# A change to a kernel

A Trainium2 kernel in raw Bass. Each change is traced through the code before it is run; then its result is given, and at the end why.

## The inputs

From the reference program:

~~~python
D_MODEL = 4096
BATCH = 1
SEQ = 256
DEPTH = 1
HEAD_DIM = 128
N_HEADS_A = D_MODEL // (2 * HEAD_DIM)
N_KV_A = N_HEADS_A // 4
GROUP_A = N_HEADS_A // N_KV_A
N_HEADS_B = D_MODEL // (2 * HEAD_DIM)
CMP_LEN = 32
CMP_STRIDE = 16
CMP_HIDDEN = 256
SEL_LEN = 64
TOP_N = 16
WIN = 512
DILATIONS = ((128, 1), (512, 4), (2048, 16))
BLK = 128
SEL_CHUNK = 32
ROPE_THETA = 10000.0
EPS = 1e-6
FORCE_BONUS = 1e4
NEG = -1e30
C_IN = (2 * N_HEADS_A * HEAD_DIM + 3 * N_HEADS_A + 6 * N_KV_A * HEAD_DIM
        + 4 * N_HEADS_B * HEAD_DIM)
kernel_name = "hymba_nsa_dilated_hybrid_block"
_drawn_inputs = setup_inputs
def setup_inputs(seed: int = 0) -> dict:
    key = jax.random.key(seed)
    ks = jax.random.split(key, 14)
    f32 = jnp.float32
    x = jax.random.normal(ks[0], (BATCH, SEQ, D_MODEL), f32)
    offset = jax.random.randint(ks[1], (BATCH, 1), 0, 1024, dtype=jnp.int32)
    positions = (offset + jnp.arange(SEQ, dtype=jnp.int32)[None, :]).astype(jnp.int32)
    pre_norm_w = 1.0 + 0.05 * jax.random.normal(ks[2], (DEPTH, D_MODEL), f32)
    post_norm_w = 1.0 + 0.05 * jax.random.normal(ks[3], (DEPTH, D_MODEL), f32)
    w_in = jax.random.normal(ks[4], (DEPTH, D_MODEL, C_IN), f32) * D_MODEL ** -0.5
    b_gate = 0.01 * jax.random.normal(ks[5], (DEPTH, 3 * N_HEADS_A), f32)
    cmp_pe_k = 0.1 * jax.random.normal(ks[6], (DEPTH, CMP_LEN, HEAD_DIM), f32)
    cmp_pe_v = 0.1 * jax.random.normal(ks[7], (DEPTH, CMP_LEN, HEAD_DIM), f32)
    cmp_wk1 = jax.random.normal(ks[8], (DEPTH, CMP_LEN * HEAD_DIM, CMP_HIDDEN), f32) * (CMP_LEN * HEAD_DIM) ** -0.5
    cmp_wk2 = jax.random.normal(ks[9], (DEPTH, CMP_HIDDEN, HEAD_DIM), f32) * CMP_HIDDEN ** -0.5
    cmp_wv1 = jax.random.normal(ks[10], (DEPTH, CMP_LEN * HEAD_DIM, CMP_HIDDEN), f32) * (CMP_LEN * HEAD_DIM) ** -0.5
    cmp_wv2 = jax.random.normal(ks[11], (DEPTH, CMP_HIDDEN, HEAD_DIM), f32) * CMP_HIDDEN ** -0.5
    mix_width = (N_HEADS_A + N_HEADS_B) * HEAD_DIM
    w_out = jax.random.normal(ks[12], (DEPTH, mix_width, D_MODEL), f32) * mix_width ** -0.5
    return {"x": x, "positions": positions, "pre_norm_w": pre_norm_w, "post_norm_w": post_norm_w,
            "w_in": w_in, "b_gate": b_gate, "cmp_pe_k": cmp_pe_k, "cmp_pe_v": cmp_pe_v,
            "cmp_wk1": cmp_wk1, "cmp_wk2": cmp_wk2, "cmp_wv1": cmp_wv1, "cmp_wv2": cmp_wv2,
            "w_out": w_out}
def setup_inputs(seed=0):
    import zlib
    import numpy as np
    out = dict(_drawn_inputs(seed))
    spreads = {}
    factors = {'b_gate': 25.285, 'cmp_pe_k': 4.866}
    for name, (base, spread) in spreads.items():
        noise = np.random.default_rng([zlib.crc32(name.encode()), seed]).standard_normal(out[name].shape)
        drawn = base * np.exp(spread * noise) if base else spread * noise
        out[name] = __import__('jax').numpy.asarray(drawn.astype(out[name].dtype))
    for name, factor in factors.items():
        out[name] = (out[name] * factor).astype(out[name].dtype)
    return out
~~~

## The kernel

This version passes the check below. Parts that the changes do not touch are left out, as marked.

~~~python
import math
from contextlib import ExitStack
import concourse.bass as bass
import numpy as np
from concourse import mybir
from concourse.alu_op_type import AluOpType as ALU
F32 = mybir.dt.float32
F32R = mybir.dt.float32r
I32 = mybir.dt.int32
ACT = mybir.ActivationFunctionType
AX = mybir.AxisListType
P = 128
D_MODEL, SEQ, HEAD = 4096, 256, 128
TILES = SEQ // P
KB = D_MODEL // P
PAIRS = KB // 2
NC = 512
GROUPS = 4
HPG = 4
N_HEADS = 16
N_GATE = 3 * N_HEADS
CMP_LEN, CMP_STRIDE, CMP_HIDDEN = 32, 16, 256
N_CMP = SEQ // CMP_STRIDE - 1
CMP_PAD = 16
ROW_STEP = 32
SCALE = HEAD ** -0.5
EPS = 1e-6
NEG = -1e30
ROPE_THETA = 10000.0
RAW_SLOTS, SPLIT_SLOTS, LEAD = 4, 4, 3
HELD = 6
WARM_UP = 9
_SIZES = [2048, 2048, N_GATE] + [512] * 6 + [2048] * 4
QA, ZA, GA, KC, VC, KSL, VSL, KW, VW, QB, KBC, VB, ZB = [sum(_SIZES[:i]) for i in range(13)]
C_KSL, C_VSL = 0, 1
C_KC, C_VC, C_VW = 2, 3, 4
C_KW, C_CMP, C_QA0 = 5, 6, 7
STARTERS = 2
C_A = 8
C_B = C_A + 2 * GROUPS - 1
C_OUT = C_B + 4 * GROUPS
N_OUT = D_MODEL // NC
FILL_KSL, FILL_HIDDEN, FILL_GATE, FILL_KW, FILL_KC, FILL_VC, FILL_A = 4, 6, 7, (8, 10), 9, 11, 12
FILLS_A, FILLS_FINAL = 11, 2
FILL_B = FILL_A + GROUPS * (FILLS_A + FILLS_FINAL) - FILLS_FINAL
FILLS_B = FILLS_FINAL + 2 + 2 + 3
FILL_LAST = FILL_B + GROUPS * FILLS_B
UNITS_A, UNITS_B = 7, 3
UNIT_B = GROUPS * UNITS_A
UNITS = [(0, 0, 4), (1, 0, 2), (1, 2, 2)]
XT_PIECES = [(0, 2), (2, 4)] + [(k, k + 4) for k in range(4, KB, 4)]
VECTOR_PIECES = [[(0, 1024), (1024, 2048), (2048, 3072), (3072, 3584), (3584, 4096)],
                 [(1536, 2048), (2048, 3072), (3072, 4096)]]
TENSOR_PIECES = [(0, 512), (512, 1024), (1024, 1536)]
TRANSFERS = sum(len(v) for v in VECTOR_PIECES) + len(TENSOR_PIECES)
MASK_COLS = 128 + 384 + 384
CONST_COLS = MASK_COLS + 2 * CMP_PAD + TILES + 64 + 2 * CMP_LEN + N_GATE + 1
def beside(n, j):
    return 2 * n + j
def build(nc, x, x_t, positions, norm_cols, consts, w_in, w1, w2, post_w, w_out, out):
    ctx = ExitStack()
    with ctx:
        at = [1152]
        def sb(name, shape, dt=F32, offset=None):
            size = 4 * math.prod(shape[1:])
            where = at[0] if offset is None else offset
            if offset is None:
                at[0] += (size + 31) // 32 * 32
            t = nc.alloc_sbuf_tensor_at(name, shape, dt, offset=where)
            return t, where
        x_parts, _ = sb("x_parts", [P, KB, 2, SEQ], F32R)
        x_hi, x_lo = x_parts[:, :, 0, :], x_parts[:, :, 1, :]
        mix_t, region = sb("mix_t", [P, KB, SEQ])
        xt_raw, _ = sb("xt_raw", [P, KB, SEQ], offset=region)
        flat, _ = sb("flat", [P, CMP_LEN, 2, 2, GROUPS * CMP_PAD], F32R, offset=region)
        y, _ = sb("y", [P, TILES, D_MODEL], offset=region)
        raw, _ = sb("raw", [P, RAW_SLOTS, 2, NC])
        w_parts, _ = sb("w_parts", [P, 2, SPLIT_SLOTS, 2, NC], F32R)
        w_hi, w_lo = w_parts[:, 0, :, :, :], w_parts[:, 1, :, :, :]
# ... lines 80 to 110 left out
        at[0] = vc_off + 4 * GROUPS * HPG * HEAD
# ... lines 112 to 127 left out
        norm_w, _ = sb("norm_w", [P, KB])
# ... lines 129 to 132 left out
        def const(width):
            nonlocal col
            col += width
            return cst[:, col - width:col]
        ident = const(P)
        causal, dilated = const(384), const(384)
# ... lines 139 to 144 left out
        def psum(name, shape):
            return ctx.enter_context(nc.psum_tensor(name, shape, F32))
        acc = psum("acc", [P, 2, TILES, NC])
        scores = psum("scores", [P, NC])
        trans = psum("trans", [P, NC])
        heads = psum("heads", [P, TILES, NC])
        sum_banks = [heads[:, 0, :], heads[:, 1, :], scores[:, :]]
        diag = rot[:, 0, 0:P]
        def sem(name):
            return ctx.enter_context(nc.semaphore(name))
        raw_landed = [sem(f"raw_landed{i}") for i in range(RAW_SLOTS)]
        norm_landed = sem("norm_landed")
        first_landed = sem("first_landed")
        first_hi = sem("first_hi")
        first_ready = sem("first_ready")
        zeros_ready = sem("zeros_ready")
        consts_landed = sem("consts_landed")
        masks_landed = sem("masks_landed")
        w2_landed = sem("w2_landed")
        xt_landed = [sem(f"xt_landed{i}") for i in range(len(XT_PIECES))]
        gate_landed = sem("gate_landed")
        xres_landed = sem("xres_landed")
        wpost_landed = [sem(f"wpost_landed{i}") for i in range(2)]
        hi_ready = sem("hi_ready")
        lo_ready = sem("lo_ready")
        weights_used = sem("weights_used")
        xhi_ready = sem("xhi_ready")
        x_ready = sem("x_ready")
        mixhi_ready = sem("mixhi_ready")
# ... lines 174 to 195 left out
        squares_done = sem("squares_done")
        squares_added = sem("squares_added")
# ... lines 198 to 226 left out
        block = ctx.enter_context(nc.Block())
        w_in_v = w_in.rearrange("(k p) c -> p k c", p=P)
        w1_v = w1.rearrange("(k p) c -> p k c", p=P)
        w_out_v = w_out.rearrange("(k p) c -> p k c", p=P)
        x_v = x.rearrange("(t p) d -> p t d", p=P)
        xt_v = x_t.rearrange("(k p) t -> p k t", p=P)
        out_v = out.rearrange("(t p) d -> p t d", p=P)
        def lag(v):
            return not isinstance(v, int) or v > 0
        def starter(n, j):
            return STARTERS * n + j
        @block.sync
        def _(sp):
            def load_pair(src, c, n, col, width=NC):
                first = sp.snap(col) if not isinstance(col, int) else col
                if lag(16 * c + n - RAW_SLOTS + 1):
                    sp.wait_ge(lo_ready, 16 * c + (n - RAW_SLOTS + 1))
                sp.dma_start(raw[:, n % RAW_SLOTS, :, 0:width],
                             src[:, 2 * n:2 * n + 2, bass.ds(first, width)]
                             ).then_inc(raw_landed[n % RAW_SLOTS], 16)
            def load_chunk(src, c, col, width=NC, start=0):
                for n in range(start, PAIRS):
                    load_pair(src, c, n, col, width)
            sp.dma_start(raw[:, 0, 0, :], w_in_v[:, 0, KSL:KSL + NC]).then_inc(first_landed, 16)
            sp.dma_start(raw[:, 0, 1, :], w_in_v[:, 1, KSL:KSL + NC]).then_inc(raw_landed[0], 16)
            for n in range(PAIRS):
                for i, (a, b) in enumerate(XT_PIECES):
                    if i > 0 and 2 * n < a <= 2 * n + 2:
                        sp.dma_start(xt_raw[:, a:b, :], xt_v[:, a:b, :]).then_inc(xt_landed[i], 16)
                for j, first in enumerate((KSL, VSL)):
                    p = starter(n, j)
                    slot = p % RAW_SLOTS
                    if p == 0:
                        continue
                    if p >= RAW_SLOTS:
                        sp.wait_ge(lo_ready, p - RAW_SLOTS + 1)
                    sp.dma_start(raw[:, slot, :, :], w_in_v[:, 2 * n:2 * n + 2, first:first + NC]
                                 ).then_inc(raw_landed[slot], 16)
                if n == 3:
                    sp.dma_start(cst[:, MASK_COLS:], consts[:, MASK_COLS:]).then_inc(consts_landed, 16)
                    sp.dma_start(pos_i[:, :], positions).then_inc(consts_landed, 16)
            sp.dma_start(cst[:, 0:MASK_COLS], consts[:, 0:MASK_COLS]).then_inc(masks_landed, 16)
            sp.dma_start(gate_raw[:, :, :], w_in_v[:, :, GA:GA + N_GATE]).then_inc(gate_landed, 16)
            sp.dma_start(w2_sb[:, :, :, :], w2).then_inc(w2_landed, 16)
            load_chunk(w_in_v, C_KC, KC)
            load_chunk(w_in_v, C_VC, VC)
            load_chunk(w_in_v, C_VW, VW)
            for n in range(PAIRS):
                for j, (src, first) in enumerate(((w_in_v, KW), (w1_v, 0))):
                    at = 16 * C_KW + beside(n, j)
                    sp.wait_ge(lo_ready, at - RAW_SLOTS + 1)
                    sp.dma_start(raw[:, at % RAW_SLOTS, :, :], src[:, 2 * n:2 * n + 2, first:first + NC]
                                 ).then_inc(raw_landed[at % RAW_SLOTS], 16)
            load_chunk(w_in_v, C_QA0, QA)
            with sp.Fori(0, GROUPS - 1) as g:
                load_chunk(w_in_v, C_A + 2 * g, ZA + NC * g)
                load_chunk(w_in_v, C_A + 1 + 2 * g, QA + NC + NC * g)
            load_chunk(w_in_v, C_B - 1, ZA + NC * (GROUPS - 1))
            with sp.Fori(0, GROUPS) as g:
                load_chunk(w_in_v, C_B + 4 * g, QB + NC * g)
                load_chunk(w_in_v, C_B + 1 + 4 * g, KBC + NC * g)
                load_chunk(w_in_v, C_B + 2 + 4 * g, VB + NC * g)
# ... lines 289 to 294 left out
            def load_residual(col):
                first = sp.snap(col) if not isinstance(col, int) else col
                for t in range(TILES):
                    sp.dma_start(x_tok[:, t, bass.ds(first, NC)], x_v[:, t, bass.ds(first, NC)]
                                 ).then_inc(xres_landed, 16)
            def load_post(j, c, col):
                first = sp.snap(col)
                sp.wait_ge(acc0_free, c - 1)
                sp.wait_ge(acc1_free, c - 1)
                sp.dma_start(wpost[:, j, :], post_w[0:1, bass.ds(first, NC)].broadcast_to([P, NC])
                             ).then_inc(wpost_landed[j], 16)
# ... lines 306 to 321 left out
        def _(pool):
            for n in range(1, PAIRS):
                pool.wait_ge(squares_done, n + 1)
                if n > 1:
                    pool.wait_ge(squares_added, n - 1)
                nc.gpsimd.tensor_tensor(square_sum, square_sum, squares[n % 2], ALU.add).then_inc(squares_added, 1)
            pool.wait_ge(sumsq_done, 1)
            pool.wait_ge(x_ready, PAIRS)
            for part in range(2):
                pad = flat[:, :, :, part, :].rearrange("p l v (h c) -> p (l v) h c", c=CMP_PAD)[
                    :, :, :, CMP_PAD - 1:CMP_PAD]
                nc.gpsimd.memset(pad.bitcast(F32), 0.0).then_inc(flat_zeroed, 1)
            def rope(src, t, chunk, tile_no):
                pool.wait_ge(acc0_free if t == 0 else acc1_free, chunk + 1)
                s4 = src[:, t, :].rearrange("p (h x d) -> p h x d", h=HPG, x=2)
                r4 = rot[:, t, :].rearrange("p (h x d) -> p h x d", h=HPG, x=2)
                m4 = rot_tmp[:, :].rearrange("p (h x d) -> p h x d", h=HPG, x=2)
                sin = trig[:, 0, t, :].unsqueeze(1).broadcast_to([P, HPG, 64])
                cos = trig[:, 1, t, :].unsqueeze(1).unsqueeze(1).broadcast_to([P, HPG, 2, 64])
                nc.gpsimd.tensor_tensor(r4, s4, cos, ALU.mult).then_inc(rope_muls, 1)
                nc.gpsimd.tensor_tensor(m4[:, :, 0, :], s4[:, :, 1, :], sin, ALU.mult).then_inc(rope_muls, 1)
                nc.gpsimd.tensor_tensor(m4[:, :, 1, :], s4[:, :, 0, :], sin, ALU.mult).then_inc(rope_muls, 1)
                pool.wait_ge(rope_muls, 3 * tile_no + 3)
                nc.gpsimd.tensor_tensor(r4[:, :, 0, :], r4[:, :, 0, :], m4[:, :, 0, :], ALU.subtract
                                        ).then_inc(rope_subs, 1)
                nc.gpsimd.tensor_tensor(r4[:, :, 1, :], r4[:, :, 1, :], m4[:, :, 1, :], ALU.add
                                        ).then_inc(rope_done, 1)
                pool.wait_ge(rope_subs, tile_no + 1)
                pool.wait_ge(rope_done, tile_no + 1)
            pool.wait_ge(trig_ready, 1)
            for t in range(TILES):
                rope(tok_b, t, C_KSL, t)
            nc.gpsimd.memset(rows_c[:, :, :, :], 0.0).then_inc(rows_zeroed, 1)
            pool.wait_ge(flat_step, 2 * 6)
            nc.gpsimd.memset(gelu_rows[:, :, :, :], 0.0).then_inc(rows_zeroed, 1)
            for t in range(TILES):
                rope(tok_a, t, C_KW, 2 + t)
            pool.wait_ge(tr_done, FILL_VC + 1)
            nc.gpsimd.memset(vc[:, :, :, :], 0.0).then_inc(vc_zeroed, 1)
            for t in range(TILES):
                rope(tok_a, t, C_QA0, 4 + t)
            with pool.Fori(0, GROUPS - 1) as g:
                for t in range(TILES):
                    rope(tok_a, t, C_A + 1 + 2 * g, 6 + t + 2 * g)
            with pool.Fori(0, GROUPS) as g:
                for j in range(2):
                    for t in range(TILES):
                        rope(tok_a, t, C_B + j + 4 * g, 12 + 2 * j + t + 4 * g)
        @block.tensor
        def _(pe):
            def gemm_pair(c, n, parity, width=NC, hi=x_hi, lo=x_lo, tiles=range(TILES), ready=None, wait_banks=True,
                          at=None, late=None):
                if n == 0 and wait_banks:
                    pe.wait_ge(acc0_free, c - 1)
                    pe.wait_ge(acc1_free, c - 1)
                at = 16 * c + n if at is None else at
                if at != 0:
                    if ready is not None:
                        pe.wait_ge(ready, n + 1)
                    pe.wait_ge(lo_ready, at + 1)
                s = (n if not isinstance(at, int) else at) % SPLIT_SLOTS
                for kk in range(2):
                    k = 2 * n + kk
                    if at == 0 and kk == 0:
                        pe.wait_ge(first_ready, 2)
                    if at == 0 and kk == 1:
                        pe.wait_ge(ready, 1)
                        pe.wait_ge(lo_ready, 1)
                    for t in tiles:
                        o = acc[:, parity, t, 0:width]
                        stat_hi, stat_lo = hi[:, k, t * P:(t + 1) * P], lo[:, k, t * P:(t + 1) * P]
                        mov_hi = w_hi[:, s, kk, 0:width] if late is None else late[:, 0, kk, :]
                        mov_lo = w_lo[:, s, kk, 0:width] if late is None else late[:, 1, kk, :]
                        nc.tensor.matmul(o, stat_hi, mov_hi, start=(k == 0), stop=False)
                        nc.tensor.matmul(o, stat_hi, mov_lo, start=False, stop=False)
                        last = nc.tensor.matmul(o, stat_lo, mov_hi,
                                                start=False, stop=(k == KB - 1))
                if tiles != (0,):
                    last.then_inc(weights_used, 1)
                elif n == PAIRS - 1:
                    last.then_inc(last_tile0, 1)
            def transpose4(src, fill):
                if fill is not None:
                    pe.wait_ge(tr_free, fill)
                for b in range(4):
                    last = nc.tensor.transpose(trans[:, b * P:(b + 1) * P], src[:, b * P:(b + 1) * P], ident)
                last.then_inc(tr_done, 1)
            def rotated(t, tile_no, fill):
                pe.wait_ge(rope_done, tile_no + 1)
                transpose4(rot[:, t, :], fill)
            def unit_scores(u, unit, q_t, keys, fills):
                t, h0, nh = UNITS[u]
                pe.wait_ge(tr_free, fills)
                pe.wait_ge(scores_free, unit)
                nk = P * (t + 1)
                for i in range(nh):
                    last = nc.tensor.matmul(scores[:, i * nk:(i + 1) * nk], q_t[:, h0 + i, t * P:(t + 1) * P],
                                            keys(h0 + i, nk), start=True, stop=True)
                last.then_inc(scores_done, 1)
            def unit_transpose(slot, unit, fill):
                pe.wait_ge(probs_ready, unit + 1)
                transpose4(probs[:, slot, :], fill)
            def unit_values(u, slot, values, fill, first, last_one):
                t, h0, nh = UNITS[u]
                pe.wait_ge(tr_free, fill + 1)
                for i in range(nh):
                    for b in range(t + 1):
                        blk = i * (t + 1) + b
                        last = nc.tensor.matmul(heads[:, t, (h0 + i) * P:(h0 + i + 1) * P],
                                                probs_t[:, slot % 2, blk * P:(blk + 1) * P], values(h0 + i, b),
                                                start=(first and blk == 0), stop=(last_one and b == t),
                                                skip_group_check=True)
                return last
            def attention_a(n, c, g, fill, unit, tiles_rotated):
                if n in (1, 2):
                    t = n - 1
                    pe.wait_ge(acc0_free if t == 0 else acc1_free, c)
                    transpose4(tok_a[:, t, :], fill + t)
                if n == 3:
# ... lines 441 to 489 left out
            def final(n, fill, tiles_mixed):
                if n in (6, 10):
                    t = (n - 6) // 4
                    pe.wait_ge(mix_ready, tiles_mixed + t + 1)
                    transpose4(mixed[:, t, :], fill + t)
# ... lines 495 to 497 left out
            for n in range(PAIRS):
                for j in range(STARTERS):
                    if starter(n, j) == STARTERS * PAIRS - 2:
# ... lines 501 to 506 left out
                        last.then_inc(sumsq_done, 1)
                    gemm_pair(j, n, 1 - j, ready=x_ready, wait_banks=False, at=starter(n, j))
            pe.wait_ge(masks_landed, 16)
            for n in range(PAIRS):
                gemm_pair(C_KC, n, 1)
            for c, parity in ((C_VC, 0), (C_VW, 1)):
                for n in range(PAIRS):
                    if n in (1, 2):
                        fill = 2 * (c - C_VC) + n - 1
                        pe.wait_ge(acc0_free if n == 1 else acc1_free, c)
                        transpose4(tok_a[:, n - 1, :], fill if fill else None)
                    gemm_pair(c, n, parity)
            pe.wait_ge(flat_step, 2 * 6)
            pe.wait_ge(gatew_step, 2)
            for n in range(PAIRS):
# ... lines 522 to 532 left out
                at = 16 * C_KW + beside(n, 1)
                pe.wait_ge(lo_ready, at + 1)
                for k in (2 * n, 2 * n + 1):
                    for v in range(2):
# ... lines 537 to 583 left out
            def attention_a_chunk(c, g, fill, unit, tiles_rotated):
                for n in range(PAIRS):
                    attention_a(n, c, g, fill, unit, tiles_rotated)
                    gemm_pair(c, n, 1)
# ... lines 588 to 607 left out
            for n in range(PAIRS):
                final(n, FILL_LAST, 4 * GROUPS - 2)
                gemm_pair(C_OUT, n, 0, ready=mix_ready_pairs)
            for i in range((N_OUT - 2) // 2):
                for j in range(2):
# ... lines 613 to 616 left out
            for t in range(TILES):
                for n in range(PAIRS - HELD, PAIRS):
                    gemm_pair(C_OUT + N_OUT - 1, n, 1, tiles=(t,), late=held.get(n))
            pe.wait_ge(xres_landed, 16 * TILES * N_OUT)
            for (c, end), bank in zip(TENSOR_PIECES, sum_banks):
                nc.tensor.matmul(bank, ident, x_tok[:, 1, c:end], start=True, stop=False)
            pe.wait_ge(y_scaled, len(TENSOR_PIECES))
            pe.wait_ge(diag_ready, 1)
            for (c, end), bank in zip(TENSOR_PIECES, sum_banks):
                nc.tensor.matmul(bank, diag, y[:, 1, c:end], start=False, stop=True).then_inc(y_summed, 1)
        @block.scalar
        def _(act):
            a, b = XT_PIECES[0]
            act.dma_start(xt_raw[:, a:b, :], xt_v[:, a:b, :]).then_inc(xt_landed[0], 16)
            act.dma_start(norm_w[:, :], norm_cols).then_inc(norm_landed, 16)
            act.wait_ge(zeros_ready, 2)
            nc.scalar.activation(stat[:, 6, :], stat[:, 5, :], ACT.Copy)
            act.wait_ge(norm_landed, 16)
            def split(c, n, width=NC):
                act.wait_ge(raw_landed[n % RAW_SLOTS], 16 * (PAIRS // RAW_SLOTS * c + n // RAW_SLOTS + 1))
                if lag(16 * c + n - SPLIT_SLOTS + 1):
                    act.wait_ge(weights_used, 16 * c + (n - SPLIT_SLOTS + 1))
                nc.scalar.activation(w_hi[:, n % SPLIT_SLOTS, :, 0:width], raw[:, n % RAW_SLOTS, :, 0:width],
                                     ACT.Copy).then_inc(hi_ready, 1)
            def evacuate(c, parity, dst, scale):
                act.wait_ge(weights_used, PAIRS * (c + 1))
                nc.scalar.activation(dst, acc[:, parity, 0, :], ACT.Copy, scale=scale).then_inc(acc0_free, 1)
            def take_fill(fill, dst, src=None, scale=1.0):
                act.wait_ge(tr_done, fill + 1)
                src = trans[:, :].rearrange("p (h t) -> p h t", h=HPG) if src is None else src
                nc.scalar.activation(dst, src, ACT.Copy, scale=scale).then_inc(tr_free, 1)
            def exp_unit(u, slot, unit):
                t, h0, nh = UNITS[u]
                nk = P * (t + 1)
                act.wait_ge(max_ready, unit + 1)
                for i in range(nh):
                    p = probs[:, slot, i * nk:(i + 1) * nk]
                    last = nc.scalar.activation(p, p, ACT.Exp, bias=negmax[:, slot, i:i + 1],
                                                accum_out=den[:, slot, i:i + 1])
                last.then_inc(exp_done, 1)
            def exp_z(t, c, tile_no):
                act.wait_ge(acc0_free if t == 0 else acc1_free, c)
                nc.scalar.activation(mixed[:, t, :], tok_b[:, t, :], ACT.Exp, scale=-1.0).then_inc(ez_ready, 1)
            r0, rq0 = scl[:, 0, 0:1], scl[:, 1, 0:1]
            def square_pair(n):
                if n == 0:
                    out = square_sum
                else:
                    out = squares[n % 2]
                    if n > 2:
                        act.wait_ge(squares_added, n - 2)
                nc.scalar.activation(out, xt_raw[:, 2 * n:2 * n + 2, :], ACT.Square).then_inc(squares_done, 1)
            def x_block(n):
                for k in (2 * n, 2 * n + 1):
                    if k == 1:
                        act.wait_ge(first_landed, 16)
                        nc.scalar.activation(w_hi[:, 0, 0, :], raw[:, 0, 0, :], ACT.Copy).then_inc(first_hi, 1)
                    act.wait_ge(xt_landed[[i for i, (a, b) in enumerate(XT_PIECES) if a <= k < b][0]], 16)
                    nc.scalar.activation(x_hi[:, k, :], xt_raw[:, k, :], ACT.Copy, scale=norm_w[:, k:k + 1]
                                         ).then_inc(xhi_ready, 1)
            for p in range(STARTERS * PAIRS + LEAD):
                n = p // STARTERS
                if p == STARTERS * PAIRS + LEAD - 1:
                    act.wait_ge(stats_ready, 1)
                    act.wait_ge(weights_used, STARTERS * PAIRS - 1)
                    nc.scalar.activation(tok_b[:, 0, :], acc[:, 1, 0, :], ACT.Copy, scale=r0).then_inc(acc0_free, 1)
                if n < PAIRS and p % STARTERS == 0:
                    x_block(n)
                    if n >= 2:
                        square_pair(n)
                if p == 0:
                    act.wait_ge(raw_landed[0], 16)
                    nc.scalar.activation(w_hi[:, 0, 1, :], raw[:, 0, 1, :], ACT.Copy).then_inc(hi_ready, 1)
                else:
                    split(0, p)
                if n < 2 and p % STARTERS == 1:
                    square_pair(n)
                if p == STARTERS * PAIRS:
                    act.wait_ge(angles_ready, 1)
                    nc.scalar.activation(trig[:, :, :, :], trig[:, :, :, :], ACT.Sin).then_inc(trig_ready, 1)
                    act.wait_ge(var_ready, 1)
                    nc.scalar.activation(stat[:, 2, :], stat[:, 1, :], ACT.Sqrt).then_inc(root_done, 1)
            evacuate(C_VSL, 0, v_tok[:, 0, 0, :], r0)
            for n in range(LEAD, PAIRS + LEAD):
                split(C_KC, n)
            evacuate(C_KC, 1, tok_a[:, 0, :], r0)
            for n in range(LEAD, PAIRS + LEAD):
                split(C_VC, n)
            evacuate(C_VC, 0, tok_a[:, 0, :], r0)
            for n in range(LEAD, PAIRS + LEAD):
                split(C_VW, n)
                if n == LEAD + 1:
                    act.wait_ge(gate_landed, 16)
                    nc.scalar.activation(gate_w[:, :, 0:N_GATE], gate_raw[:, :, :], ACT.Copy).then_inc(gatew_step, 1)
            evacuate(C_VW, 1, v_tok[:, 1, 0, :], r0)
            for p in range(LEAD, 2 * PAIRS + LEAD):
# ... lines 713 to 715 left out
                if p == 2 * PAIRS + LEAD - 1:
                    act.wait_ge(weights_used, 16 * C_KW + beside(PAIRS - 1, 0) + 1)
                    nc.scalar.activation(tok_a[:, 0, :], acc[:, 0, 0, :], ACT.Copy, scale=r0).then_inc(acc0_free, 1)
                split(C_KW, p)
            for n in range(LEAD, PAIRS + LEAD):
# ... lines 721 to 762 left out
            def mixing_frame(c, tiles_mixed):
                evacuate(c - 1, 1, tok_b[:, 0, :], r0)
                for n in range(LEAD, PAIRS + LEAD):
                    split(c, n)
                    if n - LEAD in (0, 1):
                        exp_z(n - LEAD, c, tiles_mixed + n - LEAD)
                evacuate(c, 0, tok_a[:, 0, :], rq0)
# ... lines 770 to 793 left out
            def square(n, parity):
                act.wait_ge(weights_used, PAIRS * (C_OUT + n + 1))
                act.wait_ge(acc1_free, C_OUT + n)
                nc.scalar.activation(junk[:, :], acc[:, parity, 0, :], ACT.Square, accum_out=ssq[:, parity, 0:1]
                                     ).then_inc(y_square, 1)
                act.wait_ge(y_scaled, n + 1)
                act.wait_ge(y_square, n + 1)
                nc.scalar.activation(junk[:, :], acc[:, parity, 1, :], ACT.Square, accum_out=ssq[:, parity, 1:2]
                                     ).then_inc(acc1_free, 1)
            def mix_block(n):
                act.wait_ge(weights_used, PAIRS * (C_OUT - 1) + n + 1)
                act.wait_ge(tr_free, FILL_LAST + (2 if n >= PAIRS - 2 else 0))
                nc.scalar.activation(x_hi[:, 2 * n:2 * n + 2, :], mix_t[:, 2 * n:2 * n + 2, :], ACT.Copy
                                     ).then_inc(mixhi_ready, 1)
# ... lines 808 to 825 left out
            for n in (PAIRS - 2, PAIRS - 1):
                act.wait_ge(raw_landed[n % RAW_SLOTS], 16 * (PAIRS // RAW_SLOTS * (C_OUT + N_OUT - 1) + n // RAW_SLOTS + 1))
                nc.scalar.activation(held[n][:, 0, :, :], raw[:, n % RAW_SLOTS, :, :], ACT.Copy).then_inc(hi_ready, 1)
            act.wait_ge(acc1_free, C_OUT + N_OUT - 1)
            for t in range(TILES):
# ... lines 831 to 839 left out
                act.wait_ge(final_ready, 1 + t)
            nc.scalar.activation(diag, ident, ACT.Copy, scale=scl[:, 0, 1:2]).then_inc(diag_ready, 1)
            for j, ((c, end), bank) in enumerate(zip(TENSOR_PIECES, sum_banks)):
                act.wait_ge(y_summed, j + 1)
                nc.scalar.activation(y[:, 1, c:end], bank, ACT.Copy).then_inc(y_moved, 1)
                act.wait_ge(y_moved, j + 1)
                act.dma_start(out_v[:, 1, c:end], y[:, 1, c:end]).then_inc(out_done, 16)
        @block.vector
        def _(dve):
            V = nc.vector
            links = [0]
            def link(ins):
                links[0] += 1
                ins.then_inc(chain, 1)
                dve.wait_ge(chain, links[0])
            def split(c, n, width=NC):
                dve.wait_ge(hi_ready, 16 * c + n + 1)
                s = n % SPLIT_SLOTS
                V.tensor_tensor(w_lo[:, s, :, 0:width], raw[:, n % RAW_SLOTS, :, 0:width],
                                w_hi[:, s, :, 0:width].bitcast(F32), ALU.subtract).then_inc(lo_ready, 1)
            def evacuate(c, parity, dst, scale, t=1):
                dve.wait_ge(weights_used, PAIRS * (c + 1))
                V.tensor_scalar(dst, acc[:, parity, t, :], scale, None, ALU.mult
                                ).then_inc(acc0_free if t == 0 else acc1_free, 1)
            def take_fill(fill, dst):
                dve.wait_ge(tr_done, fill + 1)
                V.tensor_scalar(dst, trans[:, :].rearrange("p (h t) -> p h t", h=HPG), 1.0, None, ALU.mult
                                ).then_inc(tr_free, 1)
            def variance(sums, t=slice(0, TILES)):
                V.tensor_scalar(stat[:, 1, t], sums, 1.0 / D_MODEL, EPS, ALU.mult, ALU.add
                                ).then_inc(var_ready, 1)
            def inverse_rms(which, then, count=1, t=slice(0, TILES)):
                dve.wait_ge(root_done, which)
                link(V.reciprocal(stat[:, 3, t], stat[:, 2, t]))
                link(V.tensor_tensor(stat[:, 4, t], stat[:, 3, t], stat[:, 3, t], ALU.mult))
                link(V.scalar_tensor_tensor(stat[:, 4, t], stat[:, 4, t], -0.5, stat[:, 1, t], ALU.mult, ALU.mult))
                V.scalar_tensor_tensor(scl[:, 0, t], stat[:, 4, t], 1.5, stat[:, 3, t], ALU.add, ALU.mult
                                       ).then_inc(then, 1)
                dve.wait_ge(then, count)
            r = [scl[:, 0, t:t + 1] for t in range(TILES)]
            rq1 = scl[:, 1, 1:2]
            def first_rest(kk, ready):
                dve.wait_ge(ready, 1)
                return V.tensor_tensor(w_lo[:, 0, kk, :], raw[:, 0, kk, :], w_hi[:, 0, kk, :].bitcast(F32), ALU.subtract)
            def x_rest(n):
                for k in (2 * n, 2 * n + 1):
                    if k == 1:
                        last.then_inc(first_ready, 1)
                        first_rest(0, first_hi).then_inc(first_ready, 1)
                    dve.wait_ge(xhi_ready, k + 1)
                    last = V.scalar_tensor_tensor(x_lo[:, k, :], xt_raw[:, k, :], norm_w[:, k:k + 1],
                                                  x_hi[:, k, :].bitcast(F32), ALU.mult, ALU.subtract)
                last.then_inc(x_ready, 1)
            turn_parts, rest = [], 2 * math.pi
            for bits in (5, 14, 23):
                turn_parts.append(round(rest * 2 ** bits) / 2 ** bits)
                rest -= turn_parts[-1]
            turn_parts.append(rest)
            def angles(step):
                if step == 0:
                    link(V.tensor_copy(pos_f[:, :], pos_i[:, :]))
                if step in (1, 2):
                    for t in range(TILES):
                        link(V.tensor_scalar(trig[:, step - 1, t, :], inv_freq, pos_f[:, t:t + 1], None, ALU.mult))
                if step == 3:
# ... lines 905 to 907 left out
                if step == 4:
                    link(V.tensor_scalar(turns[:, :, :, :], turns[:, :, :, :], 1.5 * 2 ** 23, None, ALU.add))
                    link(V.tensor_scalar(turns[:, :, :, :], turns[:, :, :, :], 1.5 * 2 ** 23, None, ALU.subtract))
                if step in (5, 6, 7, 8):
                    link(V.scalar_tensor_tensor(trig[:, :, :, :], turns[:, :, :, :], -turn_parts[step - 5],
                                                trig[:, :, :, :], ALU.mult, ALU.add))
                if step == 9:
                    link(V.tensor_scalar(trig[:, 1, :, :], trig[:, 1, :, :], math.pi / 2, None, ALU.add))
                    V.tensor_scalar(trig[:, :, :, :], trig[:, :, :, :], 3.1415925, -3.1415925, ALU.min, ALU.max
                                    ).then_inc(angles_ready, 1)
            V.memset(hidden[:, :], 0.0).then_inc(zeros_ready, 1)
            V.memset(stat[:, 5, :], 0.0).then_inc(zeros_ready, 1)
            dve.wait_ge(norm_landed, 16)
            for p in range(STARTERS * PAIRS + LEAD):
                n = p // STARTERS
                if p == STARTERS * PAIRS + LEAD - 1:
                    dve.wait_ge(weights_used, STARTERS * PAIRS - 1)
                    V.tensor_scalar(tok_b[:, 1, :], acc[:, 1, 1, :], r[1], None, ALU.mult).then_inc(acc1_free, 1)
                if n < PAIRS and p % STARTERS == 0:
                    x_rest(n)
                if p == 0:
                    first_rest(1, hi_ready).then_inc(lo_ready, 1)
                else:
                    split(0, p)
                if p % STARTERS == 1:
                    if n == 6:
                        dve.wait_ge(consts_landed, 16 * 2)
                    angles(n - 6)
                if p == STARTERS * PAIRS:
                    dve.wait_ge(sumsq_done, 1)
                    variance(trans[:, 0:TILES])
                    inverse_rms(1, rms_ready)
                    V.tensor_scalar(scl[:, 1, :], scl[:, 0, :], SCALE, None, ALU.mult).then_inc(stats_ready, 1)
                    dve.wait_ge(stats_ready, 1)
            evacuate(C_VSL, 0, v_tok[:, 0, 1, :], r[1])
# ... lines 943 to 970 left out
            for n in range(LEAD, PAIRS + LEAD):
                split(C_VW, n)
                flat_rows(1, n - LEAD)
                if n - LEAD == 11:
                    dve.wait_ge(gatew_step, 1)
                    V.tensor_tensor(gate_w[:, :, N_GATE:2 * N_GATE], gate_raw[:, :, :],
                                    gate_w[:, :, 0:N_GATE].bitcast(F32), ALU.subtract).then_inc(gatew_step, 1)
                    V.tensor_tensor(fold[:, :], ident[:, 0:64], ident[:, 64:P], ALU.add).then_inc(halves_ready, 1)
            evacuate(C_VW, 1, v_tok[:, 1, 1, :], r[1])
# ... lines 980 to 985 left out
            for v in range(2):
                V.tensor_reduce(halves[:, v, :], acc[:, 1, v, :].rearrange("p (two c) -> p c two", two=2), AX.X, ALU.add
                                ).then_inc(acc0_free if v == 0 else acc1_free, 1)
            V.tensor_copy(gate_sum, scores[0:2 * N_GATE, 0:SEQ]).then_inc(gate_moved, 1)
            for n in range(LEAD, PAIRS + LEAD):
# ... lines 991 to 1030 left out
            evacuate(C_QA0, 0, tok_a[:, 1, :], rq1)
            def mask_unit(u, slot, unit, bias):
                t, h0, nh = UNITS[u]
                nk = P * (t + 1)
                b = (bias[:, 0:P] if t == 0 else bias[:, P:3 * P]).unsqueeze(1).broadcast_to([P, nh, nk])
                p = probs[:, slot, :].rearrange("p (h n) -> p h n", h=nh)
                dve.wait_ge(scores_done, unit + 1)
                V.tensor_tensor(p, scores[:, :].rearrange("p (h n) -> p h n", h=nh), b, ALU.add
                                ).then_inc(scores_free, 1)
                dve.wait_ge(scores_free, unit + 1)
                V.tensor_reduce(negmax[:, slot, 0:nh], p, AX.X, ALU.max, negate=True).then_inc(max_ready, 1)
            def normalise_unit(u, slot, unit, recips, weights=None, gate=None):
                t, h0, nh = UNITS[u]
                nk = P * (t + 1)
                p = probs[:, slot, :].rearrange("p (h n) -> p h n", h=nh)
                f = rden[:, slot, 0:nh]
                dve.wait_ge(exp_done, unit + 1)
                V.reciprocal(f, den[:, slot, 0:nh]).then_inc(recip_done, 1)
                dve.wait_ge(recip_done, recips + 1)
                if gate is not None:
                    V.tensor_tensor(weight[:, slot, 0:nh], f, gate, ALU.mult).then_inc(weight_done, 1)
                    f = weight[:, slot, 0:nh]
                    dve.wait_ge(weight_done, weights + 1)
# ... lines 1054 to 1112 left out
            def store_mixed(at, group, fill):
                if at in (6, 10):
                    t = (at - 6) // 4
                    take_fill(fill + t, mix_t[:, bass.ds(HPG * group, HPG), t * P:(t + 1) * P])
            def mixing_frame(c, group, fill):
                evacuate(c - 1, 1, tok_b[:, 1, :], r[1])
                for n in range(LEAD, PAIRS + LEAD):
                    store_mixed(n - LEAD, group, fill)
                    split(c, n)
                    mix_tile(n - LEAD, group)
                evacuate(c, 0, tok_a[:, 1, :], rq1)
# ... lines 1124 to 1142 left out
            def scale_chunk(n, parity, cols, uses):
                dve.wait_ge(weights_used, PAIRS * (C_OUT + n + 1))
                dve.wait_ge(wpost_landed[parity], 16 * uses)
                V.tensor_tensor(y[:, 1, cols], acc[:, parity, 1, :], wpost[:, parity, :], ALU.mult).then_inc(y_scaled, 1)
                dve.wait_ge(y_square, n + 1)
                V.tensor_tensor(y[:, 0, cols], acc[:, parity, 0, :], wpost[:, parity, :], ALU.mult).then_inc(acc0_free, 1)
                dve.wait_ge(acc1_free, C_OUT + n + 1)
            def mix_rest(n):
                dve.wait_ge(mixhi_ready, n + 1)
                V.tensor_tensor(x_lo[:, 2 * n:2 * n + 2, :], mix_t[:, 2 * n:2 * n + 2, :],
                                x_hi[:, 2 * n:2 * n + 2, :].bitcast(F32), ALU.subtract).then_inc(mix_ready_pairs, 1)
            for n in range(LEAD):
                mix_rest(n)
# ... lines 1156 to 1174 left out
            for n in (PAIRS - 2, PAIRS - 1):
                dve.wait_ge(hi_ready, 16 * (C_OUT + N_OUT - 1) + n + 1)
                V.tensor_tensor(held[n][:, 1, :, :], raw[:, n % RAW_SLOTS, :, :], held[n][:, 0, :, :].bitcast(F32),
                                ALU.subtract).then_inc(lo_ready, 1)
            last_cols = slice(NC * (N_OUT - 1), NC * N_OUT)
            dve.wait_ge(wpost_landed[1], 16 * (N_OUT // 2))
            dve.wait_ge(xres_landed, 16 * TILES * N_OUT)
            dve.wait_ge(ssum_done, N_OUT - 1)
            def last_stats(t):
                one = slice(t, t + 1)
                dve.wait_ge(y_square, N_OUT + t)
                link(V.tensor_tensor(stat[:, 0, one], ssum[:, one], ssq[:, 1, one], ALU.add))
                variance(stat[:, 0, one], one)
                inverse_rms(2 + t, final_ready, 1 + t, one)
            def add_residual(t, pieces):
                for c, end in pieces:
                    if end == D_MODEL:
                        V.tensor_tensor(y[:, t, last_cols], acc[:, 1, t, :], wpost[:, 1, :], ALU.mult
                                        ).then_inc(y_scaled, 1)
                        dve.wait_ge(y_scaled, N_OUT + t)
                    V.scalar_tensor_tensor(y[:, t, c:end], y[:, t, c:end], r[t], x_tok[:, t, c:end],
                                           ALU.mult, ALU.add).then_inc(y_added, 1)
# ... lines 1197 to 1215 left out
def kernel(x, positions, pre_norm_w, post_norm_w, w_in, b_gate, cmp_pe_k, cmp_pe_v,
# ... lines 1217 to 1237 left out
    t = {n: nc.dram_tensor(n, a.shape, mybir.dt.from_np(a.dtype), kind="ExternalInput").ap()
         for n, a in arrays.items()}
    out = nc.dram_tensor("out_0", (SEQ, D_MODEL), F32, kind="ExternalOutput").ap()
# ... lines 1241 to 1245 left out
~~~

## The check

Each version is built for the chip and then run in the instruction-level simulator with its race detector on. The run must end, and the outputs must be finite and agree with the reference within bounds. A version can fail by a data race, a semaphore race, a deadlock, NaN or inf, wrong values, a read of memory that it has not written, or a refusal by the build. The simulator fills memory that was never written with NaN and refuses most reads of bytes that still belong to an earlier tile. The race detector takes semaphore waits and drains, with what follows from them, as order. Queue order serves between TensorE's matmuls and transposes, except in the row-tile case below; on another engine it does not order a compute instruction's write after an earlier compute instruction's read, whatever the distance. It also counts as data races, when nothing orders them, two engines on one PSUM bank and 32-partition quadrant, reads included; two matmuls from different row tiles of one tiling mode into one bank and quadrant; and two Pool instructions in which different Q7 cores both read or both write the same 16 partitions, the cores being counted from each operand's start partition. A wait on an engine's compute instruction covers its earlier compute instructions. Most reads of SBUF or PSUM bytes last written under another tensor's name are refused, padding included.

## Change 1, to the kernel above

~~~diff
--- before.py
+++ after.py
@@ -29,7 +29,7 @@
 ROPE_THETA = 10000.0
 RAW_SLOTS, SPLIT_SLOTS, LEAD = 4, 4, 3
 HELD = 6
-WARM_UP = 9
+WARM_UP = 6
 _SIZES = [2048, 2048, N_GATE] + [512] * 6 + [2048] * 4
 QA, ZA, GA, KC, VC, KSL, VSL, KW, VW, QB, KBC, VB, ZB = [sum(_SIZES[:i]) for i in range(13)]
 C_KSL, C_VSL = 0, 1
@@ -48,7 +48,8 @@
 UNITS_A, UNITS_B = 7, 3
 UNIT_B = GROUPS * UNITS_A
 UNITS = [(0, 0, 4), (1, 0, 2), (1, 2, 2)]
-XT_PIECES = [(0, 2), (2, 4)] + [(k, k + 4) for k in range(4, KB, 4)]
+SQUARE_STEPS = list(range(3, 11)) + [2 * n for n in range(8, PAIRS)]
+XT_PIECES = [(0, 1), (1, 2), (2, 4)] + [(k, k + 4) for k in range(4, KB, 4)]
 VECTOR_PIECES = [[(0, 1024), (1024, 2048), (2048, 3072), (3072, 3584), (3584, 4096)],
                  [(1536, 2048), (2048, 3072), (3072, 4096)]]
 TENSOR_PIECES = [(0, 512), (512, 1024), (1024, 1536)]
@@ -154,9 +155,10 @@
             return ctx.enter_context(nc.semaphore(name))
         raw_landed = [sem(f"raw_landed{i}") for i in range(RAW_SLOTS)]
         norm_landed = sem("norm_landed")
-        first_landed = sem("first_landed")
+        first_landed = [sem(f"first_landed{i}") for i in range(STARTERS)]
         first_hi = sem("first_hi")
-        first_ready = sem("first_ready")
+        first_lo = sem("first_lo")
+        first_x_lo = sem("first_x_lo")
         zeros_ready = sem("zeros_ready")
         consts_landed = sem("consts_landed")
         masks_landed = sem("masks_landed")
@@ -247,21 +249,26 @@
             def load_chunk(src, c, col, width=NC, start=0):
                 for n in range(start, PAIRS):
                     load_pair(src, c, n, col, width)
-            sp.dma_start(raw[:, 0, 0, :], w_in_v[:, 0, KSL:KSL + NC]).then_inc(first_landed, 16)
+            sp.dma_start(raw[:, 0, 0, :], w_in_v[:, 0, KSL:KSL + NC]).then_inc(first_landed[0], 16)
             sp.dma_start(raw[:, 0, 1, :], w_in_v[:, 1, KSL:KSL + NC]).then_inc(raw_landed[0], 16)
+            a, b = XT_PIECES[1]
+            sp.dma_start(xt_raw[:, a:b, :], xt_v[:, a:b, :]).then_inc(xt_landed[1], 16)
+            sp.dma_start(raw[:, 1, 0, :], w_in_v[:, 0, VSL:VSL + NC]).then_inc(first_landed[1], 16)
+            sp.dma_start(raw[:, 1, 1, :], w_in_v[:, 1, VSL:VSL + NC]).then_inc(raw_landed[1], 16)
             for n in range(PAIRS):
-                for i, (a, b) in enumerate(XT_PIECES):
-                    if i > 0 and 2 * n < a <= 2 * n + 2:
-                        sp.dma_start(xt_raw[:, a:b, :], xt_v[:, a:b, :]).then_inc(xt_landed[i], 16)
                 for j, first in enumerate((KSL, VSL)):
                     p = starter(n, j)
                     slot = p % RAW_SLOTS
-                    if p == 0:
-                        continue
                     if p >= RAW_SLOTS:
                         sp.wait_ge(lo_ready, p - RAW_SLOTS + 1)
-                    sp.dma_start(raw[:, slot, :, :], w_in_v[:, 2 * n:2 * n + 2, first:first + NC]
-                                 ).then_inc(raw_landed[slot], 16)
+                    if n > 0:
+                        sp.dma_start(raw[:, slot, :, :], w_in_v[:, 2 * n:2 * n + 2, first:first + NC]
+                                     ).then_inc(raw_landed[slot], 16)
+                    if j == 0:
+                        continue
+                    for i, (a, b) in enumerate(XT_PIECES):
+                        if i > 1 and 2 * n < a <= 2 * n + 2:
+                            sp.dma_start(xt_raw[:, a:b, :], xt_v[:, a:b, :]).then_inc(xt_landed[i], 16)
                 if n == 3:
                     sp.dma_start(cst[:, MASK_COLS:], consts[:, MASK_COLS:]).then_inc(consts_landed, 16)
                     sp.dma_start(pos_i[:, :], positions).then_inc(consts_landed, 16)
@@ -375,25 +382,28 @@
                     pe.wait_ge(acc0_free, c - 1)
                     pe.wait_ge(acc1_free, c - 1)
                 at = 16 * c + n if at is None else at
-                if at != 0:
+                halved = isinstance(at, int) and at < STARTERS
+                if not halved:
                     if ready is not None:
                         pe.wait_ge(ready, n + 1)
                     pe.wait_ge(lo_ready, at + 1)
                 s = (n if not isinstance(at, int) else at) % SPLIT_SLOTS
                 for kk in range(2):
                     k = 2 * n + kk
-                    if at == 0 and kk == 0:
-                        pe.wait_ge(first_ready, 2)
-                    if at == 0 and kk == 1:
-                        pe.wait_ge(ready, 1)
-                        pe.wait_ge(lo_ready, 1)
+                    if halved:
+                        pe.wait_ge(xhi_ready, kk + 1)
+                        pe.wait_ge(first_hi if kk == 0 else hi_ready, at + 1)
                     for t in tiles:
                         o = acc[:, parity, t, 0:width]
                         stat_hi, stat_lo = hi[:, k, t * P:(t + 1) * P], lo[:, k, t * P:(t + 1) * P]
                         mov_hi = w_hi[:, s, kk, 0:width] if late is None else late[:, 0, kk, :]
                         mov_lo = w_lo[:, s, kk, 0:width] if late is None else late[:, 1, kk, :]
                         nc.tensor.matmul(o, stat_hi, mov_hi, start=(k == 0), stop=False)
+                        if halved and t == 0:
+                            pe.wait_ge(first_lo if kk == 0 else lo_ready, at + 1)
                         nc.tensor.matmul(o, stat_hi, mov_lo, start=False, stop=False)
+                        if halved and t == 0:
+                            pe.wait_ge(first_x_lo if kk == 0 else ready, 1)
                         last = nc.tensor.matmul(o, stat_lo, mov_hi,
                                                 start=False, stop=(k == KB - 1))
                 if tiles != (0,):
@@ -626,12 +636,11 @@
                 nc.tensor.matmul(bank, diag, y[:, 1, c:end], start=False, stop=True).then_inc(y_summed, 1)
         @block.scalar
         def _(act):
+            act.dma_start(norm_w[:, :], norm_cols).then_inc(norm_landed, 16)
             a, b = XT_PIECES[0]
             act.dma_start(xt_raw[:, a:b, :], xt_v[:, a:b, :]).then_inc(xt_landed[0], 16)
-            act.dma_start(norm_w[:, :], norm_cols).then_inc(norm_landed, 16)
             act.wait_ge(zeros_ready, 2)
             nc.scalar.activation(stat[:, 6, :], stat[:, 5, :], ACT.Copy)
-            act.wait_ge(norm_landed, 16)
             def split(c, n, width=NC):
                 act.wait_ge(raw_landed[n % RAW_SLOTS], 16 * (PAIRS // RAW_SLOTS * c + n // RAW_SLOTS + 1))
                 if lag(16 * c + n - SPLIT_SLOTS + 1):
@@ -666,11 +675,16 @@
                     if n > 2:
                         act.wait_ge(squares_added, n - 2)
                 nc.scalar.activation(out, xt_raw[:, 2 * n:2 * n + 2, :], ACT.Square).then_inc(squares_done, 1)
+            def first_split(p, kk):
+                act.wait_ge(first_landed[p] if kk == 0 else raw_landed[p], 16)
+                nc.scalar.activation(w_hi[:, p, kk, :], raw[:, p, kk, :], ACT.Copy
+                                     ).then_inc(first_hi if kk == 0 else hi_ready, 1)
             def x_block(n):
                 for k in (2 * n, 2 * n + 1):
-                    if k == 1:
-                        act.wait_ge(first_landed, 16)
-                        nc.scalar.activation(w_hi[:, 0, 0, :], raw[:, 0, 0, :], ACT.Copy).then_inc(first_hi, 1)
+                    if n == 0:
+                        first_split(0, k)
+                    if k == 0:
+                        act.wait_ge(norm_landed, 16)
                     act.wait_ge(xt_landed[[i for i, (a, b) in enumerate(XT_PIECES) if a <= k < b][0]], 16)
                     nc.scalar.activation(x_hi[:, k, :], xt_raw[:, k, :], ACT.Copy, scale=norm_w[:, k:k + 1]
                                          ).then_inc(xhi_ready, 1)
@@ -682,15 +696,13 @@
                     nc.scalar.activation(tok_b[:, 0, :], acc[:, 1, 0, :], ACT.Copy, scale=r0).then_inc(acc0_free, 1)
                 if n < PAIRS and p % STARTERS == 0:
                     x_block(n)
-                    if n >= 2:
-                        square_pair(n)
-                if p == 0:
-                    act.wait_ge(raw_landed[0], 16)
-                    nc.scalar.activation(w_hi[:, 0, 1, :], raw[:, 0, 1, :], ACT.Copy).then_inc(hi_ready, 1)
-                else:
+                if p == 1:
+                    for kk in range(2):
+                        first_split(1, kk)
+                elif p > 1:
                     split(0, p)
-                if n < 2 and p % STARTERS == 1:
-                    square_pair(n)
+                if p in SQUARE_STEPS:
+                    square_pair(SQUARE_STEPS.index(p))
                 if p == STARTERS * PAIRS:
                     act.wait_ge(angles_ready, 1)
                     nc.scalar.activation(trig[:, :, :, :], trig[:, :, :, :], ACT.Sin).then_inc(trig_ready, 1)
@@ -878,17 +890,21 @@
                 dve.wait_ge(then, count)
             r = [scl[:, 0, t:t + 1] for t in range(TILES)]
             rq1 = scl[:, 1, 1:2]
-            def first_rest(kk, ready):
-                dve.wait_ge(ready, 1)
-                return V.tensor_tensor(w_lo[:, 0, kk, :], raw[:, 0, kk, :], w_hi[:, 0, kk, :].bitcast(F32), ALU.subtract)
+            def first_rest(p, kk):
+                dve.wait_ge(first_hi if kk == 0 else hi_ready, p + 1)
+                V.tensor_tensor(w_lo[:, p, kk, :], raw[:, p, kk, :], w_hi[:, p, kk, :].bitcast(F32), ALU.subtract
+                                ).then_inc(first_lo if kk == 0 else lo_ready, 1)
             def x_rest(n):
                 for k in (2 * n, 2 * n + 1):
-                    if k == 1:
-                        last.then_inc(first_ready, 1)
-                        first_rest(0, first_hi).then_inc(first_ready, 1)
+                    if n == 0:
+                        first_rest(0, k)
+                    if k == 0:
+                        dve.wait_ge(norm_landed, 16)
                     dve.wait_ge(xhi_ready, k + 1)
                     last = V.scalar_tensor_tensor(x_lo[:, k, :], xt_raw[:, k, :], norm_w[:, k:k + 1],
                                                   x_hi[:, k, :].bitcast(F32), ALU.mult, ALU.subtract)
+                    if k == 0:
+                        last.then_inc(first_x_lo, 1)
                 last.then_inc(x_ready, 1)
             turn_parts, rest = [], 2 * math.pi
             for bits in (5, 14, 23):
@@ -917,7 +933,6 @@
                                     ).then_inc(angles_ready, 1)
             V.memset(hidden[:, :], 0.0).then_inc(zeros_ready, 1)
             V.memset(stat[:, 5, :], 0.0).then_inc(zeros_ready, 1)
-            dve.wait_ge(norm_landed, 16)
             for p in range(STARTERS * PAIRS + LEAD):
                 n = p // STARTERS
                 if p == STARTERS * PAIRS + LEAD - 1:
@@ -925,9 +940,10 @@
                     V.tensor_scalar(tok_b[:, 1, :], acc[:, 1, 1, :], r[1], None, ALU.mult).then_inc(acc1_free, 1)
                 if n < PAIRS and p % STARTERS == 0:
                     x_rest(n)
-                if p == 0:
-                    first_rest(1, hi_ready).then_inc(lo_ready, 1)
-                else:
+                if p == 1:
+                    for kk in range(2):
+                        first_rest(1, kk)
+                elif p > 1:
                     split(0, p)
                 if p % STARTERS == 1:
                     if n == 6:
~~~

### Trace

1. Hunks in order.
   - `WARM_UP` goes 9 to 6.
   - `SQUARE_STEPS` is new, and `XT_PIECES[0]` is cut into (0,1) and (1,2).
   - `first_landed` becomes two semaphores, and `first_ready` gives way to `first_lo` and `first_x_lo`.
   - SP: weight halves for starters 0 and 1 are loaded separately, and the later `xt_raw` pieces go after the VSL load.
   - PE: starters 0 and 1 use a `halved` path with finer waits.
   - ACT: `norm_w` is loaded first and the `norm_landed` wait moves. `first_split` is added, and squares follow `SQUARE_STEPS`.
   - DVE: `first_rest(p, kk)` is added, `first_x_lo` is incremented and the `norm_landed` wait moves.

2. `WARM_UP`. Its use is not printed, so nothing is concluded from it. Semaphores: `first_landed` +1, `xt_landed` +1, and two names replace one, so three more in all. The Trainium skill ("Trainium Architecture — The Big Picture") gives 256 per NeuronCore. Some of the names are left out, so the total cannot be formed; the growth is small.

3. SP loads. Before the loop: `raw[:,0,0]` to `first_landed[0]`, `raw[:,0,1]` to `raw_landed[0]`, piece 1 to `xt_landed[1]`, `raw[:,1,0]` to `first_landed[1]`, `raw[:,1,1]` to `raw_landed[1]`.
   - n=0: no weight load; after j=1, piece (2,4) is issued since 0<2<=2.
   - n=1: starters 2 and 3 need no wait; then (4,8), since 2<4<=4.
   - n=2: starter 4 waits `lo_ready` 1 and starter 5 waits 2.
   - n=3: starter 6 waits 3 and starter 7 waits 4; then (8,12), since 6<8<=8.
   - n=5: starter 11 waits `lo_ready` 8; then (12,16), since 10<12<=12.
   - n=13: (28,32). Every piece is issued exactly once, and piece 0 comes from ACT.

4. Do the `raw_landed` counts still fit `split`? Slot 0 has 16 after starter 0 and slot 1 has 16 after starter 1. `split(0, 4)` waits 32 on slot 0, which starter 4 supplies. `split(0, 2)` waits 16 on slot 2. Last starter, 31: 16*(31//4+1)=128 on slot 3, and eight loads give 128. The counts close.

5. Reuse of raw slots. Starter 4 overwrites `raw[:,0]` after `lo_ready` 1. That increment is `first_rest(0,1)`. The earlier `first_rest(0,0)` on DVE is covered by it, and the ACT reads are covered through `first_hi` 1 and `hi_ready` 1. Starter 5 needs `lo_ready` 2, which is `first_rest(1,1)`; before it come `first_hi` 2 and `hi_ready` 2. Closed.

6. Halved path on PE. ACT order is w_hi(0,0), x_hi 0, w_hi(0,1), x_hi 1, w_hi(1,0), w_hi(1,1), so `first_hi` reaches 1 then 2, and `hi_ready` 1 then 2.
   - at=0, kk=0: `xhi_ready` 1 and `first_hi` 1, then `first_lo` 1 before `mov_lo`, then `first_x_lo` 1 before `stat_lo`.
   - kk=1: `xhi_ready` 2, `hi_ready` 1, `lo_ready` 1, `x_ready` 1.
   - at=1: `first_hi` 2, `first_lo` 2, `hi_ready` 2, `lo_ready` 2, while `first_x_lo` 1 and `x_ready` 1 already hold.
   - t=1 comes after the t=0 waits. Every operand has its wait.

7. Can these waits form a cycle? DVE order is first_rest(0,0), x_lo 0, first_rest(0,1), x_lo 1, first_rest(1,0), first_rest(1,1). Each needs only an ACT step from the same position. ACT needs only DMAs, plus `zeros_ready` 2 from the memsets. `split(0,4)` waits `weights_used` 1, which PE gives after at=0. No cycle here. `first_x_lo` and `x_ready` sit on different DVE instructions (k=0 and k=1), so `then_inc` is not doubled.

8. `norm_w`. ACT waits `norm_landed` before x_hi 0, and DVE waits before its first `norm_w` use in `x_rest(0)`. Nothing printed uses it earlier on either engine. Closed.

9. Squares. `SQUARE_STEPS` = 3,4,5,6,7,8,9,10,16,18,...,30, sixteen entries, so each pair is squared once and the last, 15, runs at p=30. Buffer turns: pair n>2 waits `squares_added` n-2, and Pool's addition n waits `squares_done` n+1, so order and progress hold.

10. `square_pair(n)` has no `xt_landed` wait of its own. Its only wait is `act.wait_ge(squares_added, n - 2)`. Does an earlier `x_block` on ACT cover each piece? `x_block(m)` runs at p=2m.
   - p=3, pair 0 (k 0,1): `x_block(0)` waited pieces 0 and 1.
   - p=4, pair 1 (k 2,3): `x_block(1)` at p=2.
   - p=5, pair 2 (k 4,5): `x_block(2)` at p=4 waited (4,8).
   - p=6, pair 3 (k 6,7): same piece.
   - p=7, pair 4 (k 8,9): piece (8,12) is first waited in `x_block(4)`, at p=8. Not covered.
   - p=8, pair 5 (k 10,11): covered from p=8.
   - p=9 and p=10, pairs 6 and 7 (k 12 to 15): piece (12,16) is first waited in `x_block(6)`, at p=12. Not covered.
   - p=16, pair 8 (k 16,17): `x_block(8)` at p=16. The later ones are covered likewise; p=30 reads 30,31 after `x_block(15)`.

11. Could another wait order piece (8,12) before pair 4? ACT at p=7 has waited `raw_landed[3]` 32 for starter 7, whose DMA SP issues just before the piece. The Trainium skill ("DMA: Bandwidth & Descriptors") states that DMAs are not ordered by queue or engine and that only the full completion semaphore shows landed data. Even a FIFO would not help, as the piece is later. `weights_used` 4 follows starters 0 to 3, and PE uses no k above 3 there. `squares_added` 2 concerns pairs 1 and 2. No path leads from the piece's completion to the read.

12. Piece (12,16) is worse. It is issued only after starter 11, hence after `lo_ready` 8. ACT at p=9 has waited `weights_used` 6, which implies `lo_ready` 6 only. Pair 6 can read `xt_raw[:,12:14]` before that DMA is even issued, so the bytes may still be unwritten and NaN. That symptom depends on timing, whereas the missing order does not.

13. Weighing. Weight halves, slot turns, PE waits and `norm_w` close. The fault is the ACT Square at p=7 reading `xt_raw[:, 8:10, :]` against the DMA of piece (8,12), with the same again at p=9 and p=10. It is unordered on every schedule and is met before anything downstream of the statistics. An unwritten read is the secondary form. The forecast is a data race on `xt_raw`.

Verdict before the run: it fails with a data race (chance of passing: 4 in 100).

### Result

The version failed with a data race.

~~~text
RaceCondition: Single-core race (core 0)
READ(xt_raw_51) without proper synchronization with prior op WRITE(xt_raw_51) that updates xt_landed4 to 16, but this READ only waited on xt_landed4 >= 0. The prior op is SDMA packets on HWDGE queue of SP (qSPDynamicHW) engines 0,1,2,3,4,5,6,7,8,9,10,11,12,13,14,15 (#13 on engine 0).
Prior Instruction I-120 :  SP DMACopy out=[dt.float32@xt_raw_51_set+2048:[[8192, 128], [256, 4], [1, 256]]] in=[dt.float32@in_x_t_set+262144:[[256, 128], [32768, 4], [1, 256]]] queue=qSPDynamicHW mode=Copy oob_is_err=True cce_op=AluOpType.bypass single_packet=False ant_dge_precooked=True  update:S[xt_landed4]+=16
Current Instruction I-11054 : ACT Activation wait:S[squares_added]>=2 out=[dt.float32@tok_a_69_set:[[1024, 128], [1, 512]]] in=[dt.float32@xt_raw_51_set+2048:[[8192, 128], [1, 512]], 0, 1, 0] func=ActivationFunctionType.Square  update:S[squares_done]++1
~~~

## Trying a fix

Step 10 found this fault: ACT I-11054, waiting only `squares_added` 2, is pair 4 at p=7. I-120 is piece (8,12), offset 2048 = 8*256, counted by `xt_landed4`. Pairs 6 and 7 have the same slip, so their steps move too.

~~~diff
--- before.py
+++ after.py
@@ -49,5 +49,5 @@
 UNIT_B = GROUPS * UNITS_A
 UNITS = [(0, 0, 4), (1, 0, 2), (1, 2, 2)]
-SQUARE_STEPS = list(range(3, 11)) + [2 * n for n in range(8, PAIRS)]
+SQUARE_STEPS = list(range(3, 7)) + [8, 9, 12, 13] + [2 * n for n in range(8, PAIRS)]
 XT_PIECES = [(0, 1), (1, 2), (2, 4)] + [(k, k + 4) for k in range(4, KB, 4)]
 VECTOR_PIECES = [[(0, 1024), (1024, 2048), (2048, 3072), (3072, 3584), (3584, 4096)],
~~~

Pairs 4 and 5 now follow `x_block(4)` at p=8, and pairs 6 and 7 follow `x_block(6)` at p=12, whose ACT waits cover pieces (8,12) and (12,16). The list still has sixteen ascending entries, so the `squares_done` and `squares_added` counts stand, and no wait is added that could deadlock. What remains is a second fault hidden behind this one, perhaps in the halved starters or in the unprinted use of `WARM_UP`. Chance of passing: 88 in 100.

The patched version passed the check.

The run confirms that the patched version passes the check; it was not run on a chip. The patch cures the fault for pairs 4, 6 and 7 by order that the `x_block` waits already give. It gives up part of the early squares: pairs 4 to 7 run at p=8, 9, 12 and 13 instead of 7 to 10. A wait on the piece's `xt_landed` semaphore inside `square_pair` was the other place to mend.

## Why change 1 failed

A read of DMA data on ACT is ordered only if that piece's completion follows from what ACT itself, or something that it waited for, has waited for. `square_pair(n)` has no such wait and relies on an earlier `x_block`.

In the starting kernel `square_pair(n)` followed `x_block(n)` in the same step for n>=2, and one step later for n<2, so the piece wait stood before it.

A chip could be harmed. By the Trainium skill ("DMA: Bandwidth & Descriptors") only the full completion increment shows that the data has landed. The Square could read stale bytes, and their squares would enter the sum for the RMS (not run).

The trace in hindsight. The forecast was right. Step 10 decided it by setting each square's step against the `x_block` that first waits for its piece, and step 11 ruled out `raw_landed[3]`, `weights_used` and `squares_added` as a path; both hold. The failing run settles the pair 4 race. It stopped there, so the same fault at pairs 6 and 7, and the possible read before issue in step 12, were not shown by a run; the code supports both. The patched version has neither, since pairs 6 and 7 run at p=12 and p=13, after `x_block(6)`. In step 2, `WARM_UP` rests on left-out lines; the patched version passes with it at 6.

To carry over. When a schedule list moves a DMA-fed read that has no wait of its own, tabulate for each entry the step where it runs and the first step at which that engine has waited for the piece it reads, either directly or through something that itself waited for the piece.
